# A change to a kernel

A Trainium2 kernel in raw Bass. Each change is traced through the code before it is run; then its result is given, and at the end why.

## The inputs

From the reference program:

~~~python
D_MODEL = 2048
BATCH = 1
SEQ = 256
DEPTH = 2
N_A_LAYERS = DEPTH // 2
N_B_LAYERS = DEPTH - N_A_LAYERS
SSM_WIDTH = D_MODEL // 2
SSM_GROUP = 16
SSM_GROUPS = SSM_WIDTH // SSM_GROUP
SSM_STATE = 64
DT_MIN = 0.001
DT_MAX = 0.1
N_HEADS = 16
HEAD_DIM = 128
N_KV_HEADS = 4
HEADS_PER_KV = N_HEADS // N_KV_HEADS
ATTN_WIDTH = N_HEADS * HEAD_DIM
KV_WIDTH = N_KV_HEADS * HEAD_DIM
N_BRANCH = 3
CMP_BLOCK = 32
CMP_STRIDE = 16
SEL_BLOCK = 64
N_SELECT = 16
WINDOW = 512
Q_BLOCK = 64
B_IN_WIDTH = ATTN_WIDTH * (1 + N_BRANCH) + N_BRANCH * N_HEADS
LN_EPS = 1e-5
DEEPNORM_ALPHA = (2 * DEPTH) ** 0.25
DEEPNORM_BETA = (8 * DEPTH) ** -0.25
MASK_VALUE = -1e30
FORCE_SCORE = 1e6
DEPTH_2 = 1
DIFF_WIDTH = D_MODEL // 2
SB_WIDTH = D_MODEL - DIFF_WIDTH
DIFF_QK_DIM = 64
DIFF_V_DIM = 2 * DIFF_QK_DIM
DIFF_HEADS = DIFF_WIDTH // DIFF_V_DIM
SB_HEAD_DIM = 128
SB_HEADS = SB_WIDTH // SB_HEAD_DIM
D_FF = 4 * D_MODEL
ROPE_THETA = 500000.0
ROPE_FRACTION_DEN = 4
BLOCK_Q = 128
def setup_inputs(seed=0):
    out = dict(first_inputs(seed))
    for name, value in second_inputs(seed + 1).items():
        if name != "x":
            out[name + "_2"] = value
    return out
def setup_inputs(seed=0):
    import zlib
    import numpy as np
    out = dict(_drawn_inputs(seed))
    spreads = {}
    factors = {'a_lam_re': 64.0,
     'a_b_re': 3.596,
     'a_b_im': 3.661,
     'a_c_re': 3.674,
     'a_c_im': 3.496,
     'a_b_glu': 38.178,
     'cmp_pos_k': 61.542,
     'cmp_pos_v': 8.0,
     'lambda_q1_2': 8.0,
     'lambda_k1_2': 8.0}
    for name, (base, spread) in spreads.items():
        noise = np.random.default_rng([zlib.crc32(name.encode()), seed]).standard_normal(out[name].shape)
        drawn = base * np.exp(spread * noise) if base else spread * noise
        out[name] = jnp.asarray(drawn.astype(out[name].dtype))
    for name, factor in factors.items():
        out[name] = (out[name] * factor).astype(out[name].dtype)
    return out
~~~

## The kernel

This version passes the check below. Parts that the changes do not touch are left out, as marked.

~~~python
import math
import numpy as np
import concourse.bass as bass
from concourse import mybir
F32 = mybir.dt.float32
F32R = mybir.dt.float32r
ALU = mybir.AluOpType
ACT = mybir.ActivationFunctionType
AX_X = mybir.AxisListType.X
P = 128
TOK = 256
NT = TOK // P
DM = 2048
KT = DM // P
COLS = 512
SLOTS = 8
# ... lines 17 to 20 left out
NST = 32
PH, NB = 4, TOK // 4
QST = NST // 4
HEADS, KVH, HD = 16, 4, 128
NCMP, CSTRIDE, CBLOCK = 15, 16, 32
# ... lines 26 to 33 left out
PI_B = float(np.float32(TWO_PI - PI_A - (TWO_PI - PI_A) % (2.0 ** -20)))
PI_C = float(np.float32(TWO_PI - PI_A - PI_B))
# ... lines 36 to 41 left out
U_BOUT, U_QKV, U_WOUT, U_MLP = 30, 34, 46, 50
G_AIN, G_GLU, G_AOUT, G_KV, G_NSA = 0, 4, 6, 10, 16
G_BOUT, G_QKV, G_WOUT, G_MLP = 32, 36, 48, 52
N_UNITS = 82
LAST_ROOT, LAST_TILE = 6, 3
OUT_ORDER = ([(c, k) for c in range(2) for k in range(6)] + [(c, k) for k in (6, 7) for c in range(2)]
             + [(c, k) for c in (2, 3) for k in range(SLOTS)])
OUT_DONE = [15, 16, 24, 32]
# ... lines 50 to 55 stand in the diff
        self.eng, self.sem, self.base, self.n = eng, sem, 0, 0
    def inc(self, ins):
        ins.then_inc(self.sem, 1)
        self.n += 1
        return self.base + self.n
    def wait(self, value=None):
        self.eng.wait_ge(self.sem, self.base + self.n if value is None else value)
    def link(self, ins):
        self.inc(ins)
# ... lines 65 to 71 stand in the diff
CONST_W = _at
CONST_FIRST = P + 16
def constants():
    c = np.zeros((P, CONST_W), np.float32)
    def put(name, value):
        at, width = _CONST[name]
        c[:, at:at + width] = value.reshape(P, width)
    row, col = np.arange(P)[:, None], np.arange(P)[None, :]
    put("ident", (row == col).astype(np.float32))
    diagonal = np.where(col <= row, 0.0, NEG).astype(np.float32)
    put("causal", np.concatenate([diagonal, np.zeros((P, P), np.float32), diagonal], axis=1))
# ... lines 83 to 101 stand in the diff
    n = np.arange(16)[None, None, :]
    valid = (n * CSTRIDE + CBLOCK - 1 <= t) & (n < NCMP)
    put("cmp_valid", valid.astype(np.float32))
    put("cmp_bias", np.where(valid, 0.0, NEG).astype(np.float32))
    put("steps", np.broadcast_to(PH * np.concatenate([np.arange(8), 8 * np.arange(8)]).astype(np.float32), (P, 16)))
    return c
def build(nc, ins, out):
# ... lines 109 to 112 left out
    def at(name, shape, dt, offset):
        return nc.alloc_sbuf_tensor_at(name, shape, dt, offset=offset)
    def sem(name):
        return ctx.enter_context(nc.semaphore(name))
    K1 = 1024
    RAW = at("raw", [P, SLOTS, 2, COLS], F32, base)
    WHL = at("w_high_low", [P, 2, SPLIT, 2, COLS], F32R, base + 32 * K1)
    WH, WL = (WHL[:, part, :, :, :] for part in range(2))
    XX = at("x_high_low", [P, KT, 2, TOK], F32R, base + 64 * K1)
    XH, XL = (XX[:, :, part, :] for part in range(2))
    X = at("x_rows", [P, NT, DM], F32, base + 96 * K1)
    HH = at("h_high", [P, KT, TOK], F32R, base + 112 * K1)
    HL = at("h_low", [P, KT, TOK], F32R, base + 128 * K1)
    placed = {}
    def region(start, limit):
        place = [start]
        def take(name, shape, dt=F32):
            size = int(np.prod(shape[1:])) * 4
            t = at(name, shape, dt, base + place[0])
            placed[name] = base + place[0]
# ... lines 133 to 136 left out
    END = 207 * K1 + 500
# ... lines 138 to 140 left out
    PT = small("param_cols", [P, 2, P])
    TMP = small("transposed_tmp", [P, 2, 2, TOK])
    def const(name):
        a, w = _CONST[name]
        return CST[:, a:a + w]
# ... lines 146 to 156 left out
    HNC = small("head_gains", [P, 2])
# ... lines 158 to 165 left out
    KD = ssm("tap_blocks", [P, 2, 3, P])
# ... lines 167 to 172 left out
    UP = [at(f"u_phases{i}", [P, QST, NB], F32, placed["y_cols"] + (4 + 2 * i) * K1) for i in range(2)]
# ... lines 174 to 196 left out
    KVC = at("kv_cmp", [P, 2, 2, CSTRIDE, TOK // CSTRIDE, 2, KVH], F32R, base + 112 * K1)
# ... lines 198 to 214 left out
    GT = at("gate_cols", [P, TOK], F32, placed["probs"])
    GW = at("gate_w", [P, KT, GATES], F32, base + kv_end)
    GWS = [at("gate_w_high", [P, KT, GATES], F32R, base + kv_end + 3 * K1),
           at("gate_w_low", [P, KT, GATES], F32R, base + kv_end + 6 * K1)]
    HN = at("normed_rows", [P, NT, DM], F32, base + 173 * K1)
    GB2 = at("gain_bias", [P, 2, DM], F32, base + 181 * K1)
    SQR = at("row_squares_out", [P, COLS], F32, base + 203 * K1)
    att = region(157 * K1, END)
    DQ = att("diff_q_cols", [P, 4, TOK])
    DK = att("diff_k_halves", [P, 2, 4, TOK])
    DV = att("diff_v_rows", [P, NT, COLS])
    SQ = att("sb_q_cols", [P, 4, TOK])
    SK = att("sb_k_cols", [P, 4, TOK])
    SV = att("sb_v_rows", [P, NT, COLS])
    P1 = att("probs_first", [P, 2, 384])
# ... lines 230 to 241 stand in the diff
    mlp = region(157 * K1, END)
    SUM = mlp("hidden_sums", [P, 2, COLS])
    HID = mlp("hidden_tmp", [P, 2, COLS])
    GF = mlp("last_gain", [P, DM])
    ACC = [ctx.enter_context(nc.psum_tensor(f"acc{i}", [P, NT, COLS], F32)) for i in range(2)]
    BANKS = [ctx.enter_context(nc.psum_tensor(f"banks{i}", [P, 2, COLS], F32)) for i in range(2)]
    BK = [BANKS[i // 2][:, i % 2, :] for i in range(4)]
    PAIRS = ACC + BANKS
# ... lines 250 to 252 left out
    slot_used = sem("slot_used")
    acc_free = sem("acc_free")
# ... lines 255 to 281 left out
    kv_added, kv_high, comp_turned = sem("kv_added"), sem("kv_high"), sem("comp_turned")
    comp_full, comp_act, comp_dve = sem("comp_full"), sem("comp_act"), sem("comp_dve")
    gate_split, gate_full, gate_tanh = sem("gate_split"), sem("gate_full"), sem("gate_tanh")
    gw_in = sem("gw_in")
# ... lines 286 to 292 stand in the diff
    sb_full, sb_summed = sem("sb_full"), sem("sb_summed")
    f_dve, f_pool = sem("f_dve"), sem("f_pool")
    sb_abs, sb_act = sem("sb_abs"), sem("sb_act")
    x_rows = sem("x_rows")
# ... lines 297 to 300 left out
    root_diag, root_cols, root_tables = sem("root_diag"), sem("root_cols"), sem("root_tables")
# ... lines 302 to 326 left out
    def _(sp):
        def slot(unit, s, src, view=None):
            if isinstance(unit, int) and unit == U_AIN + 1:
                sp.wait_ge(slot_used, s + 1)
            elif not isinstance(unit, int) or unit > 0:
                sp.wait_ge(lo_ready, unit * SLOTS - SLOTS + s + 1)
            dst = RAW[:, s, :, :] if view is None else view
            sp.dma_start(dst, src).then_inc(raw_in[s], 16)
# ... lines 335 to 355 left out
        def u_phases(q):
            sp.wait_ge(acc_free, q // 2 + 1)
# ... lines 358 to 361 left out
            for k in range(PH):
                for s4 in range(4):
                    dst = UP[q % 2].rearrange("p (b s) n -> p b s n", b=2)[32 * k:32 * k + 32, :, s4, :]
                    sp.dma_start(dst, UT[32 * s4:32 * s4 + 32, 2 * q:2 * q + 2, PH - 1 - k, :]).then_inc(u_in[q - 1], 16)
# ... lines 366 to 376 left out
        sp.wait_ge(slot_used, SLOTS * (U_GLU + 1))
# ... lines 378 to 396 left out
        for n in range(12):
            half, kind = divmod(n, 6)
# ... lines 399 to 412 left out
    def _(pe):
        def tick(tau, s, mode, pair, kt, start, stop, xh, xl):
# ... lines 415 to 429 left out
            ins_.then_inc(slot_used, 1)
        def gemm(unit, group, mode, xh=XH, xl=XL, ready=None, extras=None, s0=0, s1=SLOTS, kt0=0, parity=None):
            g2 = group if parity is None else parity
            if group >= 2:
                pe.wait_ge(acc_free, group - 1)
# ... lines 435 to 440 left out
        def tiles_apart(unit, pair, kt0, start, xh, xl):
            for t in range(NT):
                for s in range(SPLIT, SLOTS):
# ... lines 444 to 451 left out
                    if t:
                        ins_.then_inc(slot_used, 1)
                if t == 0:
                    ins_.then_inc(tile_full, 1)
        def tile_turn(first, n, rows=0):
            t, b = divmod(n, 4)
            if t:
                pe.wait_ge(tr_tmp, first + PORTIONS.index((0, 4 * b, 4)) + 1)
# ... lines 460 to 463 left out
        def keep_busy(group, n):
            pe.wait_ge(acc_free, group - 1)
# ... lines 466 to 489 left out
        def whole_tick(s):
# ... lines 491 to 498 left out
            ins_.then_inc(slot_used, 1)
        pe.wait_ge(const_in, 16)
        x_turn(0)
        def params_turn(n):
# ... lines 503 to 506 left out
            nc.tensor.transpose(ACC[1][:, n, 0:P], PR[:, 1 - n, :], ID).then_inc(params_full, 1)
# ... lines 508 to 532 left out
        def u_turn():
            bank = ring(u_fill())
            pe.wait_ge(acc_free, 1)
# ... lines 536 to 642 left out
        for n, (c, k) in enumerate(GLU_ORDER):
            if k == 0:
                pe.wait_ge(acc_free, G_GLU + c - 1)
# ... lines 646 to 652 left out
        pe.wait_ge(acc_free, G_AOUT + 2)
# ... lines 654 to 666 left out
        for kv_ in range(2):
            for s4 in range(4):
                s = 4 * kv_ + s4
                pe.wait_ge(lo_ready, (U_KV + 3) * SLOTS + s + 1)
                for i8 in range(8):
                    i = 8 * s4 + i8
                    half, i16 = divmod(i, CSTRIDE)
# ... lines 674 to 676 left out
                ins_.then_inc(slot_used, 1)
# ... lines 678 to 723 left out
        def group(g, more):
            def scores(n):
                if n == 0:
                    pe.wait_ge(acc_free, g * 4 + (G_NSA + 1))
# ... lines 728 to 736 left out
                else:
                    h, keys = (n - 2) % 4, KS if n < 6 else KW
                    nc.tensor.matmul(bank[:, 0:3 * P], ID_R[:, :], CAUSAL_R[:, :], start=True, stop=False, skip_group_check=True)
                    for t in range(NT):
                        lo, w = (0, P) if t == 0 else (P, TOK)
# ... lines 742 to 784 left out
        for g in range(4):
            group(g, g < 3)
# ... lines 787 to 790 left out
        pe.wait_ge(acc_free, G_BOUT + 2)
# ... lines 792 to 794 left out
        for n in range(6):
            if n == 4:
                keep_busy(G_QKV, 7)
            tile_turn(TR_H, n, 8)
        keep_busy(G_QKV, 4)
        def root_columns():
            pe.wait_ge(root_diag, 1)
# ... lines 802 to 819 stand in the diff
            if n == 4:
                pe.wait_ge(f_dve, 8)
            for m in range(2):
                nc.tensor.matmul(BK[m][:, 0:3 * P], ID_R[:, :], CAUSAL_R[:, :], start=True, stop=False, skip_group_check=True)
                for t in range(NT):
                    lo, w = (0, P) if t == 0 else (P, TOK)
                    ins_ = nc.tensor.matmul(BK[m][:, lo:lo + w], DQ[:, h, t * P:(t + 1) * P], DK[:, m, h, 0:w],
                                            start=False, stop=t == NT - 1, skip_group_check=True)
                ins_.then_inc(a_full, 1)
# ... lines 829 to 856 left out
        def sb_scores(n):
            h = n % 4
            if h == 0:
                pe.wait_ge(acc_free, G_QKV + 6 * (n // 4) + 6)
# ... lines 861 to 865 left out
        def sb_sums(n):
# ... lines 867 to 870 left out
            nc.tensor.matmul(BK[1][:, 0:384], const("later"), c, start=True, stop=False, skip_group_check=True)
            nc.tensor.matmul(BK[1][:, P:TOK], const("ones"), c[:, TOK:384], start=False, stop=True,
# ... lines 873 to 893 left out
                    if i == 4 * h + (12 if j else 9):
                        head_turn(order, 4 * j + 4)
        for n in range(12):
            j, kind = divmod(n, 6)
# ... lines 898 to 905 stand in the diff
                    second_stage("diff", j, 8 * (kind - 3) + s)
                elif j:
                    second_stage("sb", j - 1, 8 * kind + s)
            gemm(U_QKV + n, G_QKV + n, "rows" if kind in (2, 5) else "cols",
                 ready=tiles_ready(TR_H) if n == 0 else None, extras=beside)
        def residual_turns(chunk):
            pe.wait_ge(acc_free, G_WOUT + chunk + 1)
# ... lines 913 to 922 left out
        for n, (c, k) in enumerate(OUT_ORDER):
            if k == 0:
                pe.wait_ge(acc_free, G_WOUT + c - 1)
# ... lines 926 to 934 left out
        def wide(unit, free, pairs, ready=None, extras=None):
            for s in range(SLOTS):
# ... lines 937 to 940 left out
                for m in range(4):
                    if s == 0 and m % 2 == 0:
                        pe.wait_ge(acc_free, free[m // 2])
# ... lines 944 to 950 left out
                ins_.then_inc(slot_used, 1)
                if extras is not None:
                    extras(s)
        def quarter(q, first, last):
# ... lines 955 to 959 left out
            for j in range(4):
                pe.wait_ge(acc_free, g0 + (3 if j < 2 else 4))
# ... lines 962 to 972 left out
    def _(act):
        seen = [SLOTS]
        def high(base_, n=1):
            for _ in range(n):
# ... lines 977 to 980 left out
                if not isinstance(base_, int) or base_ + p >= SPLIT:
                    act.wait_ge(slot_used, base_ + (p - SPLIT + 1))
                first_one = isinstance(base_, int) and base_ + p == SLOTS
                nc.scalar.activation(WH[:, s % SPLIT, :, :], RAW[:, s, :, :], ACT.Copy).then_inc(hi_ready, SLOTS + 1 if first_one else 1)
# ... lines 985 to 991 left out
        def done(ticks, base_=0):
            act.wait_ge(slot_used, base_ + ticks)
        def squares(c):
# ... lines 995 to 1002 left out
        for dst, src in rows:
            act.dma_start(dst, src).then_inc(ssm_in, 16)
        def params_copy(n, i):
            act.wait_ge(params_full, n)
            nc.scalar.activation(PT[:, i, :], ACC[1][:, n - 1, 0:P], ACT.Copy).then_inc(params_done, 1)
# ... lines 1008 to 1015 left out
        def rounded(i0, i1):
            for i in range(i0, i1):
                act.wait_ge(tr_tmp, TR_X + i + 1)
                nc.scalar.activation(XH[:, 2 * i:2 * i + 2, :], XF[i // 4][:, 2 * i % 8:2 * i % 8 + 2, :], ACT.Copy).then_inc(xh_ready, 1)
# ... lines 1020 to 1057 left out
        def b_copy(q):
            for n in range(4):
# ... lines 1060 to 1062 left out
                nc.scalar.activation(BT[:, 2 * n:2 * n + 2, :, :].rearrange("p s r n -> p (s r n)"), bank[:, :], ACT.Copy).then_inc(ring_read, 1)
        def u_turned():
            bank = filled(u_fill())
            nc.scalar.activation(UP[0][:, :, :].rearrange("p s n -> p (s n)"), bank[:, :], ACT.Copy).then_inc(ring_read, 1)
        def bu_copy(q):
            if q:
                act.wait_ge(inputs_read, q)
            for ri in range(2):
                bank = filled(bu_fill(q, ri))
                nc.scalar.activation(BU[:, ri, :, :].rearrange("p s n -> p (s n)"), bank[:, :], ACT.Copy).then_inc(ring_read, 1)
        def taps_copy(q):
# ... lines 1074 to 1078 left out
            for s4 in range(4):
                h = slice(32 * s4, 32 * s4 + 32)
                dst = KD.rearrange("p b d c -> p (b d) c")[h, :, 32 * s4:32 * s4 + 32]
# ... lines 1082 to 1089 left out
        def decay(q):
            if q >= 2:
                act.wait_ge(scanned, q - 1)
            nc.scalar.activation(DECAY[:, q % 2, :, 1:NB], SP[:, 6, 8 * q:8 * q + 8].unsqueeze(2).to_broadcast([P, QST, NB - 1]),
                                 ACT.Copy).then_inc(decay_ready, 1)
        def u_copy(au):
# ... lines 1096 to 1101 left out
            ins_.then_inc(acc_free, 1)
        def z_epilogue(zu):
            for b in range(2):
                if b == 0:
                    done(SLOTS * (zu + 3))
                nc.scalar.activation(ZT[:, 4 * zu + 2 * b:4 * zu + 2 * b + 2, :].rearrange("p m t -> p (m t)"),
                                     ACC[zu][:, b, :], ACT.Tanh, scale=0.5).then_inc(act_part, 1)
# ... lines 1109 to 1111 left out
        def beside(tau):
# ... lines 1113 to 1119 left out
            if tau == 1:
                act.wait_ge(tab_dve, 1)
                nc.scalar.activation(SP[:, 1, :], SP[:, 3, :], ACT.Exp)
                nc.scalar.activation(SP[:, 6, :], SP[:, 3, :], ACT.Exp, scale=float(PH)).then_inc(tab_act, 1)
            if tau == 2:
                act.wait_ge(tab_dve, 2)
                nc.scalar.activation(SP[:, 4:6, :], SP[:, 4:6, :], ACT.Sin, scale=SINK).then_inc(tab_act, 1)
# ... lines 1127 to 1140 left out
            if tau == 5:
                act.wait_ge(tab_dve, 3)
                nc.scalar.activation(BASE[:, :, :, :], BASE[:, :, :, :], ACT.Sin, scale=SINK).then_inc(tab_act, 1)
# ... lines 1144 to 1211 left out
        for c in range(2):
# ... lines 1213 to 1215 left out
            for m in range(4):
# ... lines 1217 to 1219 left out
                nc.scalar.activation(ACC[c][:, m // 2, (m % 2) * TOK:(m % 2 + 1) * TOK], ACC[c][:, m // 2, (m % 2) * TOK:(m % 2 + 1) * TOK],
                                     ACT.Tanh, scale=0.5, bias=bias).then_inc(act_part, 1)
# ... lines 1222 to 1224 left out
        def tile_turned(first, m, row, gain, bias):
# ... lines 1226 to 1229 left out
            for kt in range(k0, k0 + width):
                j = kt - k0
                ins_ = nc.scalar.activation(TMP[:, m % 2, :, :].rearrange("p j t -> p (j t)")[:, j * P:(j + 1) * P],
                                            BK[k0 // 4][:, kt % 4 * P:(kt % 4 + 1) * P], ACT.Identity,
                                            scale=PT[:, row, gain + kt:gain + kt + 1], bias=PT[:, row, bias + kt:bias + kt + 1])
# ... lines 1235 to 1239 left out
        def half_copy(unit_, group, dst, scale=1.0):
            done(SLOTS * (unit_ + 1))
            nc.scalar.activation(dst, ACC[group % 2][:, 0, :], ACT.Copy, scale=scale).then_inc(act_part, 1)
        def flat(x):
            return x.rearrange("p m t -> p (m t)")
        def kvc_high(n):
            for k in range(4):
                b, half = divmod(k, 2)
                if k < 3:
                    act.wait_ge(kv_added, 3 * n + k + 1)
                else:
                    act.wait_ge(acc_free, G_KV + n + 1)
                nc.scalar.activation(KVC[:, n, half, :, :, 0, 2 * b:2 * b + 2].rearrange("p i n h -> p h n i"),
                                     KVS[:, 4 * n + k, :].rearrange("p (h n i) -> p h n i", h=2, i=CSTRIDE), ACT.Copy).then_inc(kv_high, 1)
# ... lines 1254 to 1257 left out
        def comp_rows():
            done(SLOTS * (U_KV + 4))
            for kv_ in range(2):
                nc.scalar.activation(KVS[0:8 * NCMP, 8 + kv_, 0:2 * P], BK[kv_][0:8 * NCMP, 0:2 * P], ACT.Copy).then_inc(comp_act, 1)
# ... lines 1262 to 1273 left out
        nc.scalar.activation(GT[0:GATES, :], BK[3][0:GATES, 0:TOK], ACT.Tanh, scale=0.5).then_inc(gate_tanh, 1)
        def rows_copy(g):
            for i in range(2):
# ... lines 1277 to 1279 left out
                nc.scalar.activation(TMP[:, i, :, :], BK[i].rearrange("p (j t) -> p j t", j=2)[:, :, :], ACT.Copy).then_inc(tr_tmp, 1)
        def group(g, more, base_):
            def probs(n):
# ... lines 1283 to 1288 left out
                for t in range(NT):
                    lo, w = (0, P) if t == 0 else (P, TOK)
# ... lines 1291 to 1293 left out
            def turned_probs(n):
# ... lines 1295 to 1297 left out
                if n < 2:
                    nc.scalar.activation(PTC[0:16, n, :], BK[2][0:16, :], ACT.Copy).then_inc(pt_ready, 1)
                else:
                    nc.scalar.activation(PTB[:, n % 2, :], BK[2][:, 0:384], ACT.Copy).then_inc(pt_ready, 1)
            def z_tanh_(j):
                act.wait_ge(slot_used, g * 32 + SLOTS * (U_NSA + 2 + j))
                if j:
                    act.wait_ge(z_used, g * 3 + j)
                for t in range(NT):
                    nc.scalar.activation(ZB[:, t, :], ACC[(1 + j) % 2][:, t, :], ACT.Tanh, scale=0.5).then_inc(z_tanh, 1)
# ... lines 1308 to 1321 left out
        def q_epilogue(g):
            act.wait_ge(slot_used, g * 32 + SLOTS * (U_NSA + 5))
            nc.scalar.activation(flat(QT[:, 0:2, :]), ACC[0][:, 0, :], ACT.Copy, scale=HD ** -0.5).then_inc(act_part, 1)
        done(SLOTS * (U_NSA + 1))
        nc.scalar.activation(flat(QT[:, 0:2, :]), ACC[0][:, 0, :], ACT.Copy, scale=HD ** -0.5).then_inc(act_part, 1)
        first_tick = SLOTS * (U_NSA + 1)
        assert seen[0] == first_tick + LEAD, (seen[0], first_tick)
        with act.Fori(0, 3) as g:
            seen[0] = LEAD
            group(g, True, g * 32 + first_tick)
        seen[0] = first_tick + 96 + LEAD
        group(3, False, 0)
# ... lines 1334 to 1348 left out
            nc.scalar.activation(LSM[:, 0:2], LSM[:, 0:2], ACT.Exp).then_inc(lam_act, 1)
        def raw_epilogue(n):
            unit_ = U_QKV + [0, 1, 6, 7][n]
            dst = (DQ, KR)[n % 2]
# ... lines 1353 to 1361 stand in the diff
                raw_epilogue(2 * j + kind)
                return
            if kind in (3, 4):
                return
            dst = {2: DV[:, 0, :], 5: SV[:, 0, :]}[kind]
# ... lines 1367 to 1370 left out
            half_copy(U_QKV + n, G_QKV + n, dst, RSTD[:, 0:1])
# ... lines 1372 to 1377 left out
        def head_copy(kind, order):
            act.wait_ge(tr_full, TR_MIX + order + 1)
            act.wait_ge(split_done, TR_MIX + order - 1)
            nc.scalar.activation(TMP[:, order % 2, 0, :], BK[2 if kind else 3][:, 0:TOK], ACT.Identity, bias=0.0,
                                 scale=HNC[:, kind:kind + 1]).then_inc(tr_tmp, 1)
        def second_stage(kind, j, i):
            for h in range(4):
                n = 4 * j + h
                order = 8 * j + (0 if kind == "diff" else 4) + h
                if kind == "diff":
                    if i == 4 * h:
                        for m in range(2):
                            dst = (P1, P2)[m]
# ... lines 1391 to 1393 left out
                            for t in range(NT):
                                lo, w = (0, P) if t == 0 else (P, TOK)
                                ins_ = nc.scalar.activation(dst[:, n % 2, lo:lo + w], BK[m][:, lo:lo + w], ACT.Exp,
# ... lines 1397 to 1399 left out
                    if i == 4 * h + 2:
# ... lines 1401 to 1403 left out
                        nc.scalar.activation(PT2[:, n % 2, :], BK[2][:, 0:384], ACT.Copy).then_inc(b_act, 1)
# ... lines 1405 to 1422 left out
        for n in range(12):
            j, kind = divmod(n, 6)
            def beside(s, n=n, j=j, kind=kind):
                if n < 2 and SQUARED[8 * n + s] is not None:
# ... lines 1427 to 1432 stand in the diff
                    second_stage("sb", j - 1, 8 * kind + s)
            unit(first=(lambda n=n: qkv_epilogue(n - 1)) if n else None, extras=beside, ticks=SLOTS if n else SLOTS - 3)
        for n in range(12):
            high(0)
# ... lines 1437 to 1440 left out
        def gained(chunk):
            for i in (2 * chunk, 2 * chunk + 1):
                act.wait_ge(tr_full, TR_H2 + i + 1)
                for j in range(2):
                    kt = 2 * i + j
                    ins_ = nc.scalar.activation(XH[:, kt, :], BK[i % 4][:, j * TOK:(j + 1) * TOK], ACT.Copy,
                                                scale=PT[:, 0, 48 + kt:49 + kt])
                ins_.then_inc(tr_tmp, 1)
        def last_chunk(s):
            if s == 0:
                gained(3)
            if s == 1:
                squares(3)
        high(0)
        second_stage("sb", 1, 24)
        for ticks, chunks in ((7, (0, 1)), (8, (2,)), (4, ())):
# ... lines 1457 to 1459 left out
            for c in chunks:
                act.wait_ge(acc_free, G_WOUT + c + 1)
                squares(c)
        def halves(j, b):
            return PAIRS[b if j % 2 == 0 else 2 + b].rearrange("p m (c t) -> p m c t", c=2)
        def hidden(q, j):
            act.wait_ge(slot_used, q * 64 + SLOTS * (U_MLP + j + 1))
            for b in range(2):
                if j:
                    act.wait_ge(hid_dve, q * 8 + (2 * j - 1 + b))
                nc.scalar.activation(SUM[:, b, :].rearrange("p (m t) -> p m t", m=2), halves(j, b)[:, :, 1, :], ACT.Copy).then_inc(hid_part, 1)
            for b in range(2):
                act.wait_ge(hid_dve, q * 8 + (2 * j + b + 1))
                kt = 4 * j + 2 * b
                nc.scalar.activation(flat(HH[:, kt:kt + 2, :]), HID[:, b, :], ACT.Copy).then_inc(hid_high, 1)
        def quarter(q, base_, last, extras=None):
            for j in range(8):
# ... lines 1477 to 1479 left out
                if last and j >= 5:
                    act.wait_ge(acc_free, G_MLP + 24 + j)
# ... lines 1482 to 1490 left out
        def last_tile(t):
# ... lines 1492 to 1495 left out
            nc.scalar.activation(X[:, t, 0:DM // 2], X[:, t, 0:DM // 2], ACT.Copy, scale=RSTD[:, t:t + 1]).then_inc(last_scaled, 1)
# ... lines 1497 to 1501 left out
    def _(v):
        steps = Steps(v, dve_steps)
        seen = [SLOTS]
        V = nc.vector
# ... lines 1506 to 1520 left out
        def flat(x):
            return x.rearrange("p m t -> p (m t)")
# ... lines 1523 to 1543 left out
        V.tensor_copy(PR[64:96, 1, :].rearrange("s (w p) -> s w p", w=2), LDT[64:96, :].unsqueeze(2).to_broadcast([32, 2, 64])).then_inc(rows_set, 1)
# ... lines 1545 to 1573 left out
        def base_products():
            wide = [P, NST, 16]
# ... lines 1576 to 1599 left out
        def complex_times(out, a, b, n):
            wide = [P, n, 2, NST]
# ... lines 1602 to 1609 left out
        def b_powers(q, ri):
            st = slice(8 * q, 8 * q + 8)
            wide = [P, PH, QST, 16]
# ... lines 1613 to 1628 left out
        def c_powers(q, ri):
            st = slice(8 * q, 8 * q + 8)
            wide = [P, 3, QST, 16]
# ... lines 1632 to 1646 left out
        def rotations(q, i):
            wide = [P, QST, 8, 8]
# ... lines 1649 to 1776 left out
                steps.inc(V.tensor_copy(CAUSAL_R[:, :], const("causal")))
                steps.inc(V.tensor_copy(ID_R[:, :], const("ident")))
# ... lines 1779 to 1813 left out
        def residual(unit_done, pair, chunk, alpha=None):
# ... lines 1815 to 1856 left out
        def layer_norm(order, group, unit_, first):
# ... lines 1858 to 1863 left out
            v.wait_ge(slot_used, SLOTS * unit_)
# ... lines 1865 to 1882 left out
        def half_copy(unit_, group, dst, scale=1.0):
            part()
            v.wait_ge(slot_used, SLOTS * (unit_ + 1))
            ins_ = V.tensor_scalar(dst, ACC[group % 2][:, 1, :], scale, None, ALU.mult, ALU.bypass)
            ins_.then_inc(acc_free, 1)
        def kv_pieces(x):
            return x.rearrange("p (h n i) -> p h n i", h=2, i=CSTRIDE)
        def kvc_add(n):
            pos = (PT[:, 0, 80:112], PT[:, 1, 96:128])[n]
            v.wait_ge(slot_used, SLOTS * (U_KV + n + 1))
            for k in range(4):
                b, half = divmod(k, 2)
                shift = pos[:, CSTRIDE * half:CSTRIDE * (half + 1)].unsqueeze(1).unsqueeze(1).to_broadcast([P, 2, TOK // CSTRIDE, CSTRIDE])
                V.tensor_tensor(kv_pieces(KVS[:, 4 * n + k, :]), kv_pieces(ACC[(G_KV + n) % 2][:, b, :]), shift,
                                ALU.add).then_inc(kv_added if k < 3 else acc_free, 1)
        def kvc_low(n, k):
            b, half = divmod(k, 2)
# ... lines 1900 to 1902 left out
            else:
                v.wait_ge(acc_free, G_KV + n + 1)
# ... lines 1905 to 1948 left out
        def group(g, more, base_):
            def maxima(n):
                v.wait_ge(s_full, g * 10 + (n + 1))
                if n < 2:
# ... lines 1953 to 1956 left out
                    V.tensor_tensor(c, c, NM[:, n, 0:4].unsqueeze(2).to_broadcast([P, 4, 16]), ALU.subtract).then_inc(nm_ready, 1)
                    return
                for t in range(NT):
                    lo, w = (0, P) if t == 0 else (P, TOK)
# ... lines 1961 to 1988 left out
            def z_epilogue(j):
                v.wait_ge(o_read, g * 10 + (2, 6, 10)[j])
                for t in range(NT):
# ... lines 1992 to 1994 left out
                    if t:
                        ins_.then_inc(acc_free, 1)
                        v.wait_ge(acc_free, g * 4 + (G_NSA + 2 + j))
# ... lines 1998 to 2025 left out
        def q_epilogue(g, share):
            v.wait_ge(act_part, share)
            v.wait_ge(slot_used, g * 32 + SLOTS * (U_NSA + 5))
            V.tensor_scalar(flat(QT[:, 2:4, :]), ACC[0][:, 1, :], HD ** -0.5, None, ALU.mult, ALU.bypass).then_inc(acc_free, 1)
# ... lines 2030 to 2064 left out
        def root_diagonals():
            v.wait_ge(rstd_rows, 5)
            for t in range(NT):
                ins_ = V.tensor_scalar(RD[:, t, :], ID, RSTD[:, t:t + 1], None, ALU.mult, ALU.bypass)
# ... lines 2069 to 2072 left out
        def rotary_tables():
            v.wait_ge(root_cols, 1)
            steps.link(V.tensor_copy(RR[:, :], BK[3][:, 0:TOK]))
            for name in ("cos", "sin"):
                steps.inc(V.tensor_tensor(const(name), const(name), RR[:, :], ALU.mult))
# ... lines 2078 to 2082 left out
        def lambdas():
            v.wait_ge(lam_act, 1)
            steps.link(V.tensor_tensor(LSM[:, 2:3], LSM[:, 1:2], LSM[:, 0:1], ALU.subtract))
            steps.inc(V.tensor_scalar(LSM[:, 3:4], LSM[:, 2:3], -LAM_INIT, None, ALU.add, ALU.bypass))
# ... lines 2087 to 2117 stand in the diff
                return
            v.wait_ge(slot_used, SLOTS * (U_QKV + n + 1))
            if j and kind == 3:
                v.wait_ge(c_full, 8)
            for b in range(2):
                dst = (SQ if kind == 3 else SK)[:, 2 * b:2 * b + 2, :]
                ins_ = V.scalar_tensor_tensor(dst, ACC[(G_QKV + n) % 2][:, b, :].rearrange("p (m t) -> p m t", m=2),
                                              HD ** -0.5 if kind == 3 else 1.0, RR[:, :].unsqueeze(1).to_broadcast([P, 2, TOK]),
                                              ALU.mult, ALU.mult)
                if b:
                    ins_.then_inc(acc_free, 1)
# ... lines 2129 to 2134 left out
        def normed(order):
            v.wait_ge(r_pool, order + 1)
            for t in range(NT):
                ins_ = V.tensor_scalar(ON[:, order % 2, t, :], BK[3][:, t * P:(t + 1) * P],
                                       SM[:, order % 2, 20 + t:21 + t], None, ALU.mult, ALU.bypass)
# ... lines 2140 to 2143 left out
        def head_split(order, kt):
            v.wait_ge(tr_tmp, TR_MIX + order + 1)
            split(HH[:, kt, :], HL[:, kt, :], TMP[:, order % 2, 0, :])
        def diagonal(x):
            return x.rearrange("p (b q) -> p b q", b=3)[:, 0:3:2, :]
        def second_stage(kind, j, i):
            for h in range(4):
# ... lines 2151 to 2153 left out
                if kind == "diff":
                    if i == 4 * h:
                        for m in range(2):
                            v.wait_ge(a_full, 2 * n + m + 1)
                            for t in range(NT):
                                lo, w = (0, P) if t == 0 else (P, TOK)
# ... lines 2160 to 2167 left out
                        for t in range(NT):
                            lo, w = (0, P) if t == 0 else (P, TOK)
# ... lines 2170 to 2182 left out
                else:
                    if j and i == 4 * h + 8:
                        mean_square(order)
                    if i == 4 * h:
# ... lines 2187 to 2189 left out
                        steps.link(V.tensor_scalar(b, s_, 0.0, None, ALU.min, ALU.bypass))
# ... lines 2191 to 2196 left out
                        V.tensor_tensor(diagonal(c), diagonal(c), const("strict").unsqueeze(1).to_broadcast([P, 2, P]),
# ... lines 2198 to 2208 left out
        for n in range(12):
            j, kind = divmod(n, 6)
            def beside(s, n=n, j=j, kind=kind):
                if n < 2 and NATURAL[8 * n + s] is not None:
                    natural(NATURAL[8 * n + s])
                if n == 1:
                    if s == 3:
                        root()
                    if s == 4:
# ... lines 2218 to 2230 stand in the diff
                    second_stage("sb", j - 1, 8 * kind + s)
            unit(first=(lambda n=n: qkv_epilogue(n - 1)) if n else None, extras=beside, ticks=SLOTS if n else SLOTS - 3)
        for n in range(12):
            low(0)
# ... lines 2235 to 2267 left out
        def hidden(q, j):
            for b in range(2):
# ... lines 2270 to 2273 left out
                if b:
                    ins_.then_inc(acc_free, 1)
                else:
                    steps.inc(ins_)
            for b in range(2):
                if b:
                    v.wait_ge(acc_free, q * 8 + (G_MLP + j + 1))
# ... lines 2281 to 2286 left out
            for b in range(2):
                kt = 4 * j + 2 * b
                v.wait_ge(hid_high, q * 8 + (2 * j + b + 1))
                V.tensor_tensor(flat(HL[:, kt:kt + 2, :]), HID[:, b, :], f32(flat(HH[:, kt:kt + 2, :])), ALU.subtract).then_inc(h_ready, 1)
# ... lines 2291 to 2320 left out
        def last_tile(t):
            xr = X[:, t, 3 * COLS:]
            if t:
                v.wait_ge(slot_used, SLOTS * (U_MLP + 32))
# ... lines 2325 to 2339 left out
    def _(pool):
        GP = nc.gpsimd
        steps = Steps(pool, pool_steps)
# ... lines 2343 to 2350 left out
        for dst, src in rows:
            pool.dma_start(dst, src).then_inc(params_in, 16)
# ... lines 2353 to 2370 left out
        for half in range(2):
# ... lines 2372 to 2380 left out
            pool.wait_ge(gain_in, 32 * (half + 1))
            if half == 0:
                steps.n = 1
            for n in range(4):
                t, part_ = n % 2, slice(n // 2 * COLS, (n // 2 + 1) * COLS)
                xr = X[:, t, half * DM // 2 + n // 2 * COLS:half * DM // 2 + (n // 2 + 1) * COLS]
                pool.wait_ge(slot_used, U_KV * SLOTS + 3 + 16 * half + 4 * n)
                steps.link(GP.tensor_tensor(xr, xr, GB[:, 0, part_], ALU.mult))
                pool.wait_ge(slot_used, U_KV * SLOTS + 5 + 16 * half + 4 * n)
# ... lines 2390 to 2402 left out
        for m in range(2):
            GP.memset(DK[64 - 64 * m:128 - 64 * m, m, :, :], 0.0).then_inc(zeroed, 1)
# ... lines 2405 to 2414 left out
        def second_stage(kind, j, i):
            for h in range(4):
# ... lines 2417 to 2421 left out
                else:
                    if j and i == 4 * h + 8:
                        head_rsqrt(order)
                    if i == 4 * h + 5:
                        pool.wait_ge(sb_act, 3 * n + 3)
                        d = SA[:, n % 2, :].rearrange("p (b q) -> p b q", b=3)[:, 0:3:2, :]
                        GP.tensor_tensor(d, d, const("strict").unsqueeze(1).to_broadcast([P, 2, P]), ALU.mult).then_inc(f_pool, 1)
# ... lines 2429 to 2458 left out
~~~

## The check

Each version is built for the chip and then run in the instruction-level simulator with its race detector on. The run must end, and the outputs must be finite and agree with the reference within bounds. A version can fail by a data race, a semaphore race, a deadlock, NaN or inf, wrong values, a read of memory that it has not written, or a refusal by the build. The simulator fills memory that was never written with NaN and refuses most reads of bytes that still belong to an earlier tile.

## Change 1, to the kernel above

~~~diff
--- before.py
+++ after.py
@@ -50,6 +50,8 @@
 GLU_ORDER = [(0, 0), (0, 1), (0, 2), (1, 0), (1, 1), (0, 3), (1, 2), (1, 3)]
 NATURAL = [0, 1, 2, 3, 4, None, None, None, 5, 6, 7] + [None] * 5
 SQUARED = [None, 0, 1, 2, 3, None, None, None, 4, 5, 6, 7] + [None] * 4
+PARTNERS_AT = [(1, 7), (2, 3), (7, 1), (8, 1)]
+ROTARY_AT = [(2, 1), (2, 5), (7, 4), (8, 4)]
 PORTIONS = [(0, 0, 4), (0, 4, 4), (1, 0, 2), (1, 2, 2), (1, 4, 4), (0, 8, 4), (1, 8, 4), (0, 12, 4), (1, 12, 4)]
 class Steps:
     def __init__(self, eng, sem):
@@ -65,7 +67,7 @@
         self.wait()
 _CONST = {}
 _at = 0
-for _name, _width in [("ident", P), ("steps", 16), ("causal", 3 * P), ("rotate", P), ("strict", P), ("later", P), ("ones", P),
+for _name, _width in [("ident", P), ("steps", 16), ("causal", 3 * P), ("strict", P), ("later", P), ("ones", P),
                       ("cos", TOK), ("sin", TOK), ("cmp_bias", NT * 16), ("cmp_valid", NT * 16)]:
     _CONST[_name] = (_at, _width)
     _at += _width
@@ -83,19 +85,13 @@
     put("strict", (row < col).astype(np.float32))
     put("later", (row > col).astype(np.float32))
     put("ones", np.ones((P, P), np.float32))
-    rot = np.zeros((P, P), np.float32)
     inv_freq = (np.float32(500000.0) ** (-np.arange(0, 16, 2, dtype=np.float32) / np.float32(16))).astype(np.float32)
     cos, sin = np.ones((P, TOK), np.float32), np.zeros((P, TOK), np.float32)
     pos = np.arange(TOK, dtype=np.float32)
     for d in range(P):
-        if d % 64 < 8:
-            rot[d + 8, d] = -1.0
-        elif d % 64 < 16:
-            rot[d - 8, d] = 1.0
         if d % 64 < 16:
             angle = pos * inv_freq[d % 8]
-            cos[d], sin[d] = np.cos(angle), np.sin(angle)
-    put("rotate", rot)
+            cos[d], sin[d] = np.cos(angle), np.sin(angle) * (1 if d % 64 >= 8 else -1)
     put("cos", cos)
     put("sin", sin)
     t = np.arange(NT)[None, :, None] * P + np.arange(P)[:, None, None]
@@ -230,12 +226,13 @@
     P2 = att("probs_second", [P, 2, 384])
     PT2 = att("mixed_cols", [P, 2, 384])
     SA, SB, SC = (at(f"stick_{x}", [P, 2, 384], F32, placed[y]) for x, y in zip("abc", ("probs_first", "probs_second", "mixed_cols")))
-    RT = att("rotary_tmp", [P, 2, TOK])
+    RT0 = att("rotary_tmp", [P, 2, TOK])
     ON = att("head_rows", [P, 2, NT, HD])
     JUNK = att("squares", [P, NT, HD])
     SM = att("head_small", [P, 2, 24])
     RR = att("root_columns", [P, TOK])
     KR = att("diff_k_cols", [P, 4, TOK])
+    RT = [RT0, TMP[:, :, 1, :]]
     RD = at("root_diagonals", [P, NT, P], F32, placed["rotary_tmp"])
     LAM4 = at("lambda_rows", [P, 4, 64], F32, base + 206 * K1)
     LSM = at("lambda_small", [P, 8], F32, base + 207 * K1)
@@ -286,7 +283,7 @@
     s_full, nm_ready, p_ready = sem("s_full"), sem("nm_ready"), sem("p_ready")
     t_full, pt_ready, o_full, o_read = sem("t_full"), sem("pt_ready"), sem("o_full"), sem("o_read")
     z_tanh, z_used = sem("z_tanh"), sem("z_used")
-    rot_raw, rot_full = sem("rot_raw"), sem("rot_full")
+    rot_raw, partners_in, rot_used = sem("rot_raw"), sem("partners_in"), sem("rot_used")
     a_full, b_full, c_full = sem("a_full"), sem("b_full"), sem("c_full")
     a_dve, a_act, w_dve = sem("a_dve"), sem("a_act"), sem("w_dve")
     b_act, ss_act, ms_dve, r_pool, on_dve = sem("b_act"), sem("ss_act"), sem("ms_dve"), sem("r_pool"), sem("on_dve")
@@ -802,18 +799,11 @@
             for t_ in range(NT):
                 ins_ = nc.tensor.matmul(BK[3][:, t_ * P:(t_ + 1) * P], const("ones"), RD[:, t_, :], start=True, stop=True)
             ins_.then_inc(root_cols, 1)
-        def rotate(n):
-            pair = [G_QKV, G_QKV + 1, G_QKV + 6, G_QKV + 7][n] % 2
-            dst = (DQ, KR)[n % 2]
-            for b in range(2):
-                pe.wait_ge(rot_raw, 2 * n + b + 1)
-                ins_ = nc.tensor.matmul(ACC[pair][:, b, :], const("rotate"),
-                                        dst[:, 2 * b:2 * b + 2, :].rearrange("p m t -> p (m t)"), start=True, stop=True)
-                ins_.then_inc(rot_full, 1)
         def diff_scores(n):
             h = n % 4
             if h == 0:
                 pe.wait_ge(acc_free, G_QKV + 6 * (n // 4) + 3)
+                pe.wait_ge(rot_used, 2 * (n // 4) + 2)
                 pe.wait_ge(zeroed, 7)
             if n:
                 pe.wait_ge(a_act, 2 * n)
@@ -898,8 +888,6 @@
             def beside(s, n=n, j=j, kind=kind):
                 if n == 0 and s in (1, 3):
                     tile_turn(TR_H, 6 + s // 2, 8)
-                if s == 1 and kind in (1, 2):
-                    rotate(2 * j + kind - 1)
                 if n == 1 and s == 5:
                     root_columns()
                 if kind >= 3:
@@ -1353,9 +1341,22 @@
             done(SLOTS * (unit_ + 1))
             if n >= 2:
                 act.wait_ge(a_full, 8)
+                act.wait_ge(rot_used, n - 1)
+            nc.scalar.activation(flat(dst[:, 0:2, :]), ACC[n % 2][:, 0, :], ACT.Copy,
+                                 scale=64 ** -0.5 if n % 2 == 0 else 1.0).then_inc(rot_raw, 1)
+        def partners(n):
+            dst = (DQ, KR)[n % 2]
+            if n == 0:
+                act.wait_ge(root_cols, 1)
+            else:
+                act.wait_ge(rot_used, n)
+            act.wait_ge(rot_raw, n + 1)
+            act.wait_ge(acc_free, [G_QKV, G_QKV + 1, G_QKV + 6, G_QKV + 7][n] + 1)
             for b in range(2):
-                nc.scalar.activation(flat(dst[:, 2 * b:2 * b + 2, :]), ACC[n % 2][:, b, :], ACT.Copy,
-                                     scale=64 ** -0.5 if n % 2 == 0 else 1.0).then_inc(rot_raw, 1)
+                for lo in (0, 64):
+                    for a in range(2):
+                        act.dma_start(RT[b][lo + 8 * a:lo + 8 * a + 8, :, :],
+                                      dst[lo + 8 - 8 * a:lo + 16 - 8 * a, 2 * b:2 * b + 2, :]).then_inc(partners_in, 16)
         def qkv_epilogue(n):
             j, kind = divmod(n, 6)
             if kind < 2:
@@ -1427,6 +1428,8 @@
                     row_square(SQUARED[8 * n + s])
                 if n == 2 and s == 2:
                     lambda_powers()
+                if (n, s) in PARTNERS_AT:
+                    partners(PARTNERS_AT.index((n, s)))
                 if kind >= 3:
                     second_stage("diff", j, 8 * (kind - 3) + s)
                 elif j:
@@ -2087,31 +2090,40 @@
             v.wait_ge(hn_in, 32)
             steps.link(V.tensor_scalar(HNC[:, 0:1], HNC[:, 0:1], 1.0 - LAM_INIT, None, ALU.mult, ALU.bypass))
         def rotary(n):
-            group = [G_QKV, G_QKV + 1, G_QKV + 6, G_QKV + 7][n]
             dst = (DQ, KR)[n % 2]
+            v.wait_ge(partners_in, 128 * (n + 1))
             for b in range(2):
-                v.wait_ge(rot_full, 2 * n + b + 1)
                 d = dst[:, 2 * b:2 * b + 2, :]
                 wide = [P, 2, TOK]
-                ins_ = V.tensor_tensor(RT[:, :, :], ACC[group % 2][:, b, :].rearrange("p (m t) -> p m t", m=2),
-                                       const("sin").unsqueeze(1).to_broadcast(wide), ALU.mult)
+                ins_ = V.tensor_tensor(RT[b][:, :, :], RT[b][:, :, :], const("sin").unsqueeze(1).to_broadcast(wide), ALU.mult)
                 steps.inc(ins_)
                 steps.link(V.tensor_tensor(d, d, const("cos").unsqueeze(1).to_broadcast(wide), ALU.mult))
                 if n % 2:
                     for m in range(2):
                         half = slice(64 * m, 64 * m + 64)
-                        ins_ = V.tensor_tensor(DK[half, m, 2 * b:2 * b + 2, :], d[half, :, :], RT[half, :, :], ALU.add)
+                        ins_ = V.tensor_tensor(DK[half, m, 2 * b:2 * b + 2, :], d[half, :, :], RT[b][half, :, :], ALU.add)
                         if m == 0:
                             steps.inc(ins_)
                 else:
-                    ins_ = V.tensor_tensor(d, d, RT[:, :, :], ALU.add)
+                    ins_ = V.tensor_tensor(d, d, RT[b][:, :, :], ALU.add)
                 if b:
-                    ins_.then_inc(acc_free, 1)
+                    ins_.then_inc(rot_used, 1)
+                    v.wait_ge(rot_used, n + 1)
                 else:
                     steps.link(ins_)
+        def raw_epilogue(n):
+            dst = (DQ, KR)[n % 2]
+            v.wait_ge(slot_used, SLOTS * (U_QKV + [0, 1, 6, 7][n] + 1))
+            v.wait_ge(rot_raw, n + 1)
+            if n >= 2:
+                v.wait_ge(a_full, 8)
+                v.wait_ge(rot_used, n - 1)
+            V.tensor_scalar(flat(dst[:, 2:4, :]), ACC[n % 2][:, 1, :], 64 ** -0.5 if n % 2 == 0 else 1.0, None,
+                            ALU.mult, ALU.bypass).then_inc(acc_free, 1)
         def qkv_epilogue(n):
             j, kind = divmod(n, 6)
             if kind < 2:
+                raw_epilogue(2 * j + kind)
                 return
             if kind in (2, 5):
                 half_copy(U_QKV + n, G_QKV + n, (DV if kind == 2 else SV)[:, 1, :], RSTD[:, 1:2])
@@ -2218,13 +2230,12 @@
                         root_diagonals()
                     if s == 5:
                         rotary_tables()
-                        rotary(0)
                 if n == 2 and s == 0:
                     lambda_sums()
                 if n == 2 and s == 4:
                     lambdas()
-                if s == 1 and (n == 7 or kind == 2):
-                    rotary(2 * j + kind - 1)
+                if (n, s) in ROTARY_AT:
+                    rotary(ROTARY_AT.index((n, s)))
                 if kind >= 3:
                     second_stage("diff", j, 8 * (kind - 3) + s)
                 elif j:
~~~

### Trace

1. The hunks, in order.
- `PARTNERS_AT`, `ROTARY_AT`: new (unit, tick) places for `partners` and `rotary`.
- `_CONST` loses `"rotate"`; later constants move down by 128 columns.
- `constants()`: `rot` removed; the sign moves into `sin`.
- `RT0` replaces `RT`; `RT = [RT0, TMP[:, :, 1, :]]`; `RD` still aliases `rotary_tmp`.
- Semaphores: `rot_full` removed; `partners_in` and `rot_used` added.
- PE: `rotate` removed with its writes to `ACC`; `diff_scores` gains a `rot_used` wait; the call site goes.
- ACT: `raw_epilogue` copies bank 0 only; `partners` issues eight SBUF-to-SBUF DMAs into `RT[b]`; a call site is added.
- DVE: `rotary` waits on `partners_in`, works in place on `RT[b]` and increments `rot_used`; the new `raw_epilogue` copies bank 1 and increments `acc_free`; call sites move.

2. Constants. `CONST_FIRST = P + 16` still covers `ident` and `steps`, which stay first. The printed uses go through `const(name)`, so the shift is followed. For signs, `rot[d + 8, d] = -1` gave out[d] = -in[d+8] for d%64 < 8, and out[d] = +in[d-8] for 8 ≤ d%64 < 16. In the new code, a = 0 copies `dst[lo+8:lo+16]` to `RT[b][lo:lo+8]` with `sin` times -1, and a = 1 copies `dst[lo:lo+8]` to `RT[b][lo+8:lo+16]` with +1. The two agree.

3. Counts. `rot_raw` now rises by 1 per `raw_epilogue`, to 4; ACT and DVE both wait for n+1. `partners_in` rises by 2·2·2·16 = 128 per call, matching `128 * (n + 1)`. Can DMAs of call n+1 fill the count of call n? They are issued after `act.wait_ge(rot_used, n)`, which follows `rotary(n-1)` and thus its full count, so only one call is in flight. `acc_free` formerly got one increment per rotated group from `rotary`; it now gets one from DVE `raw_epilogue` for groups G_QKV+0, 1, 6, 7. That increment follows `v.wait_ge(rot_raw, n + 1)`, so both banks have been read before PE reuses the pair. ACT reads bank 0 and DVE bank 1 of `ACC[n % 2]`, different banks; group parity 36, 37, 42, 43 mod 2 = 0, 1, 0, 1 equals n % 2.

4. Deadlock? `partners(0)` at (1,7) needs `root_cols`: PE makes it at (1,5) after `root_diagonals` on DVE at (1,4). It needs `acc_free` ≥ 37 from DVE's first step of unit 1. `rotary(0)` at (2,1) follows. `partners(1)` at (2,3) needs `rot_used` ≥ 1 from (2,1), and `acc_free` ≥ 38 from the start of unit 2. `rotary(1)` is at (2,5); `diff_scores(0)` in unit 3 needs `rot_used` ≥ 2. ACT `raw_epilogue(2)` at the start of unit 7 needs `rot_used` ≥ 1; `partners(2)` at (7,1) needs 2; `rotary(2)` is at (7,4); `raw_epilogue(3)` needs 2; `partners(3)` at (8,1) needs 3; `diff_scores(4)` in unit 9 needs 4, from (8,4). Every wait listed here points to an earlier tick. The bodies of `unit`, `high` and `low` are left out, so their lead is not traced.

5. Who writes each partition of `RT[b]` before `V.tensor_tensor(RT[b][:, :, :], RT[b][:, :, :], sin, ALU.mult)` reads it? The DMAs cover lo=0: 0–7 and 8–15; lo=64: 64–71 and 72–79. That is 32 partitions. The multiply reads all 128, so partitions 16–63 and 80–127 are read with whatever they held. The old code filled all 128 from the matmul result in PSUM, with zeros in those rows. The new code relies on `sin` being 0 there, which needs finite old contents, since NaN times 0 is NaN.

6. `RT0` in `rotary(0)`, b = 0. On the other 96 partitions the diff adds no memset or other write under the name `rotary_tmp`, and the old first write was the multiply that now reads it. The bytes themselves are not fresh: `RD` is placed at `placed["rotary_tmp"]` with shape [P, 2, 128], 1 KiB of the 2 KiB, written by `root_diagonals` under the name `root_diagonals`. The second 1 KiB is located as follows: 157 + 4 + 8 + 4 + 4 + 4 + 4 = 185 KiB, plus three of 3 KiB gives 194 KiB, so `RT0` is 194–196 KiB. `GB2` starts at 181 KiB with 16 KiB and spans it. So on 96 partitions the first KiB last belonged to `RD`, and the second to `GB2`, another earlier tile, or nobody. The simulator refuses most reads of bytes that still belong to an earlier tile. This read occurs on every schedule, at (2,1).

7. `RT[1] = TMP[:, :, 1, :]`, the read. `tile_turned` writes `TMP[:, m % 2]` flattened at columns j·128 for `width` up to 4, which reaches j = 1 of the tile, and `rows_copy` writes `TMP[:, i, :, :]` whole. Those bytes are written under the same name, on all partitions, with finite values, so this read is allowed.

8. `RT[1]`, ordering. The DMAs of `partners(0)` write `TMP` after DVE has read it for the TR_H portions. The chain is: DVE's `acc_free` increment to 37 follows `slot_used` for all of unit 0, whose matmuls wait on `tiles_ready(TR_H)`. That body is left out. `head_copy` and `head_split` use `TMP[:, order % 2, 0, :]`, disjoint from index 1. In unit 7 nothing printed touches index 1.

9. `RD` against the DMA writes to `RT0`: PE's read of `RD` ends with `root_cols`, and `act.wait_ge(root_cols, 1)` precedes the DMAs, which orders them.

10. Sources of the DMAs. Heads 0–1 are covered by `act.wait_ge(rot_raw, n + 1)`, heads 2–3 by the `acc_free` wait on DVE's copy. `rotary` overwrites `d` only after the full `partners_in` count. Rewriting `DQ` in `raw_epilogue(2)` waits `a_full` ≥ 8 and `rot_used` ≥ 1; `KR` in `raw_epilogue(3)` waits `rot_used` ≥ 2. `DK` in `rotary(3)` follows DVE's own `a_full` ≥ 8 wait.

11. Inside `rotary`: `steps.inc` on the `sin` product and `steps.link` on the `cos` product wait for both before the add. After b = 1, `v.wait_ge(rot_used, n + 1)` holds DVE. Both SBUF inputs of each `tensor_tensor` start on the same partition, 0 or 64. The DMAs are plain fp32 copies with partitions in dim 0, legal from the ACT queue.

12. Weighing. Counts, signs and wait order hold. The fault certain on every schedule is step 6: the first instruction of `rotary(0)` reads 96 partitions of `rotary_tmp` never written under that name, whose first KiB holds `RD`'s data. A refusal at that read comes before any NaN could spread. The possible race on `TMP` in step 8 rests on unseen lines and ranks lower. The expected result is a refused read of another tile's bytes.

Verdict before the run: it reads memory that it has not written, or goes out of bounds (chance of passing: 17 in 100).

### Result

The version read memory that it had not written, or went out of bounds.

~~~text
RuntimeError: Attempt to read data for sbuf tensor rotary_tmp_142 (id: 99) accessed memory that's potentially conflicting with
  - gain_bias_128 (line 110, 
~~~

## Trying a fix

Step 6 found this fault: `rotary_tmp_142` in the message is `RT0`, and `gain_bias_128` is `GB2`, which spans its bytes; the list is cut there. A repair must give all 128 partitions of `RT0` finite data, after `RD` is read and before the DMAs of `partners(0)`.

~~~diff
--- before.py
+++ after.py
@@ -1348,5 +1348,5 @@
             dst = (DQ, KR)[n % 2]
             if n == 0:
-                act.wait_ge(root_cols, 1)
+                act.wait_ge(root_cols, 2)
             else:
                 act.wait_ge(rot_used, n)
@@ -2231,4 +2231,5 @@
                     if s == 5:
                         rotary_tables()
+                        V.memset(RT0[:, :, :], 0.0).then_inc(root_cols, 1)
                 if n == 2 and s == 0:
                     lambda_sums()
~~~

The memset stands where the old first write of `rotary_tmp` stood, after DVE's wait for `root_cols`, so `RD` has been read. ACT's wait for 2 puts the DMAs after it. The extra increment follows the counted one, so waits for 1 stay sound, and DVE at (1,5) precedes ACT at (1,7). Rows outside the DMAs stay 0. What remains is the order on `TMP`, which likely holds but rests on left-out lines. Chance of passing: 77 in 100.

The patched version passed the check.

The run confirms that the printed patch removes the refusal and uncovers no second fault; it was not run on a chip. The patch cures the fault: rows 16–63 and 80–127 of `RT0` hold zero. `partners(0)` now also waits for the memset. "A repair must give all 128 partitions" is too strong: limiting the `sin` products and the adds to the 16-partition slices would also avoid the read. In `rotary(1)` and `rotary(3)` the add also fills `DK`, so the other rows of `DK` would then need a plain copy of `d`.

## Why change 1 failed

The rule is the check's own: most reads of bytes that still belong to an earlier tile are refused, and this one was. In the kernel before the change, the multiply read `ACC`, which the matmul with `const("rotate")` had filled on all 128 partitions, and wrote all of `RT` before any read.

On a chip the stale rows meet `sin` = 0 and vanish if finite; whether they always are is not settled by the printed lines (not run).

The trace in hindsight. The verdict before the run was right. Steps 5 and 6 decided it. Step 6 left the owner of the second KiB open ("`GB2`, another earlier tile, or nobody"); the message names `gain_bias`. `RD`, which steps 6 and 12 put first, is absent from the printed part of the message, which is cut short. Steps 4 and 8 rested on left-out bodies. The patched version leaves `RT[1]` as it was and changes one wait, the one on `root_cols` in `partners(0)`; the check found no deadlock and no race on `TMP` in it. On the chip this is not run.

To carry over. When a full-tile write is replaced by writes into some partitions and a later op then reads the whole tile, list the partitions written under that name and find which earlier tile holds the rest. A zero multiplier does not make that read legal to the simulator.
